# A change to a kernel

A Trainium2 kernel in Tile. Each change is traced through the code before it is run; then its result is given, and at the end why.

## The inputs

From the reference program:

~~~python
D_MODEL = 1024
BATCH = 1
SEQ = 1024
DEPTH = 2
CTX_LEN = 256
GRID_W = 64
Q_BLOCK = 128
ROPE_BASE = 10000.0
EPS = 1e-6
GQA_HEADS = 8
GQA_KV_HEADS = 2
GQA_HEAD_DIM = 64
MLA_HEADS = 8
MLA_Q_RANK = 256
MLA_KV_RANK = 128
MLA_NOPE_DIM = 64
MLA_ROPE_DIM = 32
MLA_V_DIM = 64
ATTN_WIDTH = GQA_HEADS * GQA_HEAD_DIM + MLA_HEADS * MLA_V_DIM
ATTN_SPLITS = (GQA_HEADS * GQA_HEAD_DIM, GQA_KV_HEADS * GQA_HEAD_DIM, GQA_KV_HEADS * GQA_HEAD_DIM,
               MLA_Q_RANK, MLA_KV_RANK, MLA_ROPE_DIM, ATTN_WIDTH)
ATTN_IN = (GQA_HEADS + 2 * GQA_KV_HEADS) * GQA_HEAD_DIM + MLA_Q_RANK + MLA_KV_RANK + MLA_ROPE_DIM + ATTN_WIDTH
HY_WIDTH = D_MODEL
HY_ORDER = 2
HY_SHORT = 3
HY_BANDS = 16
HY_EMB = 1 + 2 * HY_BANDS
HY_FFN = 64
HY_FAST_DECAY = 0.3
HY_SLOW_DECAY = 1.5
HY_DECAY_TARGET = 1e-2
kernel_name = "hybrid_gqa_mla_hyena_prefix_dit"
~~~

The reference program's inputs, by name, type and shape:

~~~text
x: float32 [1, 1024, 1024]
c: float32 [1, 1024]
ctx: float32 [1, 256, 1024]
c_ctx: float32 [1024]
ada_w: float32 [2, 1024, 3072]
ada_b: float32 [2, 3072]
norm_w: float32 [2, 1024]
attn_w_in: float32 [1, 1024, 2208]
attn_q_norm: float32 [1, 64]
attn_k_norm: float32 [1, 64]
mla_q_norm: float32 [1, 256]
mla_kv_norm: float32 [1, 128]
mla_w_uq: float32 [1, 256, 768]
mla_w_ukv: float32 [1, 128, 1024]
attn_w_out: float32 [1, 1024, 1024]
hy_w_in: float32 [1, 1024, 4096]
hy_conv_w: float32 [1, 3, 3072]
hy_conv_b: float32 [1, 3072]
hy_ffn_w1: float32 [1, 33, 64]
hy_ffn_b1: float32 [1, 64]
hy_ffn_w2: float32 [1, 64, 64]
hy_ffn_b2: float32 [1, 64]
hy_ffn_w3: float32 [1, 64, 4096]
hy_ffn_b3: float32 [1, 4096]
hy_freq: float32 [1, 64]
hy_skip: float32 [1, 2, 1024]
hy_w_out: float32 [1, 1024, 1024]
final_norm_w: float32 [1024]
~~~

## The kernel

This version passes the check below. Parts that the changes do not touch are left out, as marked.

~~~python
from collections import deque
from contextlib import ExitStack
import numpy as np
import concourse.bass as bass
import concourse.tile as tile
from concourse import mybir
F32 = mybir.dt.float32
F32R = mybir.dt.float32r
AF = mybir.ActivationFunctionType
ALU = mybir.AluOpType
AX = mybir.AxisListType
PSUM = bass.MemoryType.PSUM
DRAM = bass.MemoryType.DRAM
P = 128
D = 1024
T = 1024
NT = 8
# ... lines 18 to 45 left out
class Streams:
# ... lines 47 to 50 left out
    def add(self, prio, gen, delay=0.0):
# ... lines 52 to 66 left out
    def run(self):
        while self.live:
            for s in sorted(self.live, key=lambda s: s[:2]):
                if s[4] is not None and s[4]():
                    s[4] = None
                    s[3] = max(s[3], self.now)
            ok = [s for s in self.live if s[4] is None]
# ... lines 74 to 80 left out
def mm3(nc, ps, lh, ll, rh, rl, start, stop):
    nc.tensor.matmul(ps, lh, rh, start=start, stop=False)
    nc.tensor.matmul(ps, lh, rl, start=False, stop=False)
    nc.tensor.matmul(ps, ll, rh, start=False, stop=stop)
def f(ap):
    return ap.bitcast(F32)
def backbone(tc, I, out):
# ... lines 88 to 95 left out
    def nm(s):
        cnt[0] += 1
        return f"{s}_{cnt[0]}"
# ... lines 99 to 114 left out
        ps = bank(got[0])
# ... lines 116 to 121 left out
    zd = dram.tile([NT, P, T], F32, tag="zd", name="zd")
# ... lines 123 to 134 left out
    def rstd_of(pl, ssq, n, d, name):
        s = pl.tile([P, n], F32, tag="rs_s", bufs=3, name=nm(name))
        nc.scalar.activation(s, ssq, AF.Sqrt, bias=eps, scale=1.0 / d)
# ... lines 138 to 158 left out
    def ada_first(pl, who, take):
        bT = pl.tile([P, 2, NK], F32, tag="adab", bufs=1, name=nm("adab"))
        ps = psum.tile([P, 512], F32, tag="c", bufs=1, name=nm("pada"))
# ... lines 162 to 173 left out
        ps = psum.tile([P, 512], F32, tag="c", bufs=1, name=nm("pada"))
        for j in range(4):
            nc.tensor.transpose(ps[:, j * P:(j + 1) * P], row[:, j * P:(j + 1) * P], ident)
        pv = ps.rearrange("p (j i r) -> p i j r", i=4, r=32)
        yield
        for r, n_ in enumerate(who):
            modulation(n_, 0, bT, [pv[:, 2 * i:2 * i + 2, :, r] for i in range(2)])
    def modulation(n_, layer, bT, cols):
# ... lines 182 to 186 left out
        ada[n_, layer, "shift"], ada[n_, layer, "scale"] = sh, sc
    def row_product(acc, w, k):
        s_ = sc0[:, k:k + 1]
        if k:
            nc.vector.scalar_tensor_tensor(acc, w, s_, acc, ALU.mult, ALU.add)
        else:
            nc.vector.tensor_scalar(acc, w, s_, 0.0, ALU.mult, ALU.add)
    def row_T(ps, acc, c):
        for j in range(4):
            nc.tensor.matmul(ps[:, 2 * j:2 * j + 2], acc[:, j * P:(j + 1) * P], ones[:, 0:2], start=True, stop=True)
        i, k = c // 2, slice(4 * (c % 2), 4 * (c % 2) + 4)
        nc.vector.tensor_tensor(ada["l", 1, ("shift", "scale")[i]][:, k], ps[:, 0:8:2], b1T[:, i, k], ALU.add)
    def modulate_T(pl, xr, hi, lo, t0, A, S):
        n = len(xr)
        W = n * P
        for k in range(NK):
            ps = pq()
            for i, t in enumerate(xr):
                nc.tensor.transpose(ps[:, i * P:(i + 1) * P], t[:, k * P:(k + 1) * P], ident)
            hv = hi[:, k, t0:t0 + W]
            nc.scalar.activation(hv, ps[:, :W], AF.Identity, bias=S[:, k:k + 1], scale=A[:, k:k + 1])
            raw = pl.tile([P, W], F32, tag="mraw", bufs=2, name=nm("mraw"))
            nc.vector.tensor_scalar(raw, ps[:, :W], A[:, k:k + 1], S[:, k:k + 1], ALU.mult, ALU.add)
            nc.gpsimd.tensor_tensor(lo[:, k, t0:t0 + W], raw, f(hv), ALU.subtract)
    def sum_sq(pl, xt, bufs=3):
# ... lines 212 to 215 left out
    def normalise(pl, xt, bufs=3):
# ... lines 217 to 221 left out
    def qtile(s):
        return qp.tile([P, T], F32R, tag="q", bufs=16, name=nm(s))
# ... lines 224 to 232 left out
    hxl = hxp.tile([P, NK, 256], F32R, tag="hxl", name="hxl")
    ENG = {mybir.EngineType.PE, mybir.EngineType.Activation, mybir.EngineType.DVE, mybir.EngineType.Pool}
    fp_es = ExitStack()
    fp = fp_es.enter_context(pool("filt", "right"))
    craw = fp.tile([P, 2, NK], F32, tag="craw", name="craw")
# ... lines 238 to 253 stand in the diff
            return
# ... lines 255 to 275 stand in the diff
    pre_es = ExitStack()
    pre = pre_es.enter_context(pool("pre"))
    xsrcs = [src[t] for src, n in ((I["ctx"].rearrange("b (g m) d -> g m (b d)", m=P), NC),
                                   (I["x"].rearrange("b (m g) d -> g m (b d)", g=NT), NT)) for t in range(n)]
    rr = fp.tile([P, NC + NT], F32, tag="rr", name="rr")
    def modulations():
        load, take = ada_weights()
        for n in L0:
            for _ in range(n):
# ... lines 285 to 288 left out
        for t in ("shift", "scale"):
            ada["l", 1, t] = cp.tile([P, NK], F32, tag=t + "l1", name=t + "l1")
    def row_stats():
# ... lines 292 to 303 left out
        nc.scalar.activation(rr, rr, AF.Sqrt, bias=eps, scale=1.0 / D)
        nc.vector.reciprocal(rr, rr)
        yield
    def xprep():
# ... lines 308 to 315 left out
        for t in range(NC + NT):
            who, t0 = ("x", t * P) if t < NC else ("l", (t - NC) * P)
            A, Sh = ada[who, 0, "scale"], ada[who, 0, "shift"]
# ... lines 319 to 321 left out
            for k0 in (0, 4):
# ... lines 323 to 328 left out
                for i in range(4):
                    k = k0 + i
                    nc.scalar.activation(raw[:, i], ps[:, i * P:(i + 1) * P], AF.Identity, bias=Sh[:, k:k + 1], scale=A[:, k:k + 1])
# ... lines 332 to 336 left out
                for (hi, lo), r in dst:
                    nc.vector.tensor_copy(hi, r)
                    nc.gpsimd.tensor_tensor(lo, r, f(hi), ALU.subtract)
    def in_products(ps, who, t, ks):
        for k, wh, wl in ks:
            hh, hl = (x[:, k, t * P:(t + 1) * P] for x in (hxh, hxl)) if who == "x" else h0_of(k, t * P, P)
            mm3(nc, ps, hh, hl, wh, wl, k == 0, k == NK - 1)
    def pull(g, n=1):
        for _ in range(n):
# ... lines 346 to 348 left out
    with tc.manual_schedule(engines=ENG):
        mp_es = ExitStack()
        mp = mp_es.enter_context(pool("mlp", "right"))
        emb = mp.tile([33, 2, 1024], F32, tag="emb", name="emb")
        nc.sync.dma_start(emb, I["emb"])
        w1 = mp.tile([33, 64], F32, tag="w1", name="w1")
        nc.sync.dma_start(w1, I["hy_ffn_w1"][0])
        w2 = mp.tile([P, 64], F32, tag="w2", name="w2")
        vecs = mp.tile([P, 3], F32, tag="vecs", name="vecs")
        b1, fr, b2 = (vecs[:, i:i + 1] for i in range(3))
        hs = (slice(0, 64), slice(64, 128))
        nc.sync.dma_start(vecs, I["mlp_cols"])
        nc.sync.dma_start(craw, I["c2"])
        nc.sync.dma_start(w2, I["mlp_w2"])
        pull(mods)
# ... lines 364 to 371 stand in the diff
            k = mp.tile([P, 512], F32, tag="sk", bufs=2, name=nm("sk"))
            nc.vector.tensor_scalar(k, a, 1.0 / (2 * np.pi), MAGIC, ALU.mult, ALU.add)
            nc.vector.tensor_scalar(k, k, MAGIC, 0.0, ALU.subtract, ALU.add)
            for c in (C1, C2):
                nc.vector.scalar_tensor_tensor(a, k, -c, a, ALU.mult, ALU.add)
            nc.vector.tensor_scalar(a, a, PI_IN, -PI_IN, ALU.min, ALU.max)
            return a
        args, pss, decs, pws = {}, {}, {}, {}
# ... lines 380 to 400 stand in the diff
            h1 = mp.tile([P, 512], F32, tag="h1", bufs=2, name=nm("h1"))
            nc.scalar.activation(h1, args[q], AF.Sin)
            pss[q] = pq()
            for h in hs:
                nc.tensor.matmul(pss[q][h, :], w2[h, :], h1[h, :], start=True, stop=True)
# ... lines 406 to 418 stand in the diff
        hidden(0)
        taps(0)
        nc.sync.dma_start(ident, I["ident"])
        nc.sync.dma_start(nwT, I["norm_cols"])
        pull(mods, PM[3])
# ... lines 424 to 469 stand in the diff
                nc.tensor.matmul(ps[:, i * CB:(i + 1) * CB], FBk[:, 4 * uc + 2 * j + i, :], aus[p, uc][:, 2 * j + i, :],
                                 start=True, stop=True)
            return ps
        def spectra(p, uc, j, ps):
            u0 = 4 * uc + 2 * j
            tail = p == NT - 1
            if tail and u0 % 8 > 3:
                kc = fw.tile([P, 4, P], F32, tag="dec", bufs=2, name=nm("kc")).rearrange("p (h u) c -> p h u c", h=2)
            else:
                kc = fw.tile([P, 2, 2, P], F32, tag="kc", bufs=2, name=nm("kc"))
# ... lines 480 to 486 stand in the diff
        def first_half():
            for j, (who, t) in enumerate([("x", 0), ("x", 1)] + [("l", t) for t in range(5)]):
                if j > 3:
                    first_bk.append(pq())
                elif j % 2 == 0:
# ... lines 492 to 496 left out
        for n in range(N + 6):
            p, q = n // 4, n % 4
            if n == N + 1:
                for g in (mods, stats, toks):
                    assert next(g, g) is g
                pre_es.close()
            if n == W1N:
                w0 = [ckp.tile([P, KEYS], F32R if i else F32, tag=t, bufs=1, name=nm("w0"))[:, :4 * 288].rearrange("p (k n) -> p k n", k=4)
                      for i, t in enumerate(CK)]
                nc.sync.dma_start(w0[0], win[:, 0:4, 0:288])
            pb, ub = divmod(n - 6, 4)
            if 0 < n < N:
                taps(n)
            decay(n + 1)
            if n >= 6:
# ... lines 512 to 524 stand in the diff
                if (n - 5) % 4 == 0:
                    pn = pq()
                    r = (n - 5) // 4
                    nc.tensor.matmul(pn[:, :CB], ones, sums.pop(r), start=True, stop=True)
                if n - 5 < 4 * NT - 4:
                    regroup(*divmod(n - 5, 4))
                if n == N:
                    regroup(NT - 1, 0)
                if n == N + 1:
                    for uc in range(1, 4):
                        regroup(NT - 1, uc)
            if n >= 6:
                spectra(pb, ub, 1, ps1)
            if n >= 5 and n - 5 < 4 * NT and (n - 5) % 4 == 0:
# ... lines 539 to 548 stand in the diff
            if n < 12:
                pull(stats)
            if n in (11, 12):
                pull(toks)
            if 12 < n < 33:
                pull(toks, 2)
            if n == W1N + 2:
                for k in range(4):
                    nc.scalar.copy(w0[1][:, k], w0[0][:, k])
                    nc.gpsimd.tensor_tensor(w0[2][:, k], w0[0][:, k], f(w0[1][:, k]), ALU.subtract)
# ... lines 559 to 564 left out
    for _ in first_products:
# ... lines 566 to 571 left out
    space = gtp.tile([P, NK, T], F32, tag="gT", name="space")
# ... lines 573 to 594 left out
    def in_chunks():
        wp = wa_es.enter_context(pool("wa"))
        W = 320
        def load(p):
# ... lines 599 to 601 left out
            elif p < len(pieces):
                rows[p] = wp.tile([P, W], F32, tag="wr", bufs=WR, name=nm("wr"))
                w, c0, _ = chunks[ci]
                nc.sync.dma_start(rows[p][:, :w], win[:, k, c0:c0 + w])
        def split(p):
            w = chunks[pieces[p][0]][0]
            r = rows.pop(p)
# ... lines 609 to 611 left out
            nc.gpsimd.tensor_tensor(wl[:, :w], r[:, :w], f(wh[:, :w]), ALU.subtract)
# ... lines 613 to 624 left out
        for ci in range(4):
            w, _, outs = chunks[ci]
# ... lines 627 to 630 left out
            for gi, size in enumerate(SIZES[ci]):
                if (ci, gi) == (3, 1):
# ... lines 633 to 635 left out
                    for k in range(0, NK, 2):
                        nc.scalar.copy(wh[:, k:k + 2], r[:, k:k + 2])
                        nc.gpsimd.tensor_tensor(wl[:, k:k + 2], r[:, k:k + 2], f(wh[:, k:k + 2]), ALU.subtract)
                group = [tiles.popleft() for _ in range(size)]
# ... lines 640 to 642 left out
                else:
                    two = pw()
                    bk = [two[:, :512], two[:, 512:]] + [pq() for _ in range(size - 2)]
                for hf in range(2):
                    last = gi == len(SIZES[ci]) - 1 and hf == 1
                    for j, ((who, t), ps) in enumerate(zip(group, bk)):
# ... lines 649 to 652 left out
                        if hf == 1 and j:
                            for (who, t), ps in list(zip(group, bk))[0 if j == 1 else j:j + 1]:
                                for dst, c0, at, n in outs:
                                    if dst is not pC or who == "l":
# ... lines 657 to 668 left out
    def gates():
        nonlocal gT
        with pool("wg") as wp:
            wt = {}
            def load(n):
                if n < 16:
# ... lines 675 to 680 left out
                    (nc.gpsimd if n < 8 else nc.vector).tensor_tensor(wl, r, f(wh), ALU.subtract)
                    wt[n] = wh, wl
            wt[0] = box["g0"][1:]
            for n in range(16):
                hf, i = divmod(n, 8)
                load(n + 1)
                wh, wl = wt.pop(n)
                ps = pw()[:, :512]
                for k in range(NK):
                    mm3(nc, ps, wh[:, k], wl[:, k], *h0_of(k, 512 * hf, 512), k == 0, k == NK - 1)
                    if k % 2:
                        yield 1.28, 0
                if n == 0:
                    yield lambda: "rows" in done
                    gT = gtp.tile([P, NK, T], F32, tag="gT", name="gT")
# ... lines 696 to 701 left out
    def rope(rp, dst, x, n, h, C_, S_, hq):
        w = 4 * hq
        t1 = rp.tile([P, 1280], F32, tag="rt1", bufs=1, name=nm("rt1"))[:, :n * h * w].rearrange("p (t h e) -> p t h e", h=h, e=w)
        t2 = rp.tile([P, 1024], F32, tag="rt2", bufs=1, name=nm("rt2"))[:, :n * h * w].rearrange("p (t h e) -> p t h e", h=h, e=w)
        for hf in range(2):
            b_ = 2 * hq * hf
            for a_ in range(2):
                o_ = slice(b_ + a_ * hq, b_ + (a_ + 1) * hq)
                i_ = slice(b_ + (1 - a_) * hq, b_ + (2 - a_) * hq)
                nc.gpsimd.tensor_tensor(t2[:, :, :, o_], x[:, :, :, i_], S_[:, :, o_].unsqueeze(2).to_broadcast([P, n, h, hq]), ALU.mult)
        nc.vector.tensor_tensor(t1, x, C_.unsqueeze(2).to_broadcast([P, n, h, w]), ALU.mult)
        nc.vector.tensor_tensor(dst, t1, t2, ALU.add)
# ... lines 714 to 717 left out
    def elementwise():
# ... lines 719 to 753 left out
        nc.scalar.activation(rk[:, 0:20], ss[:, 0:20], AF.Sqrt, bias=eps, scale=1.0 / 64)
        nc.scalar.activation(rk[:, 20:30], ss[:, 20:30], AF.Sqrt, bias=eps, scale=1.0 / 128)
# ... lines 756 to 783 left out
        nc.scalar.activation(r2[:, 0:64], ss2[:, 0:64], AF.Sqrt, bias=eps, scale=1.0 / 64)
        nc.scalar.activation(r2[:, 64:72], ss2[:, 64:72], AF.Sqrt, bias=eps, scale=1.0 / 256)
# ... lines 786 to 801 left out
    def latents():
# ... lines 803 to 806 left out
        for t0, t1 in KB3:
            c = slice(t0 * P, t1 * P)
# ... lines 809 to 813 left out
            nc.vector.tensor_tensor(ckl[:, c], ps[:, :W], f(ckh[:, c]), ALU.subtract)
# ... lines 815 to 817 left out
        for t0, t1 in KB3:
            c = slice(t0 * P, t1 * P)
# ... lines 820 to 828 left out
    QA, QB = {}, {}
# ... lines 830 to 835 left out
        ka, kb, kc = box["K", h]
        return ka, QA[h], lambda gi, cs: [(kb, QB[h][:, cs]), (ka, QA[h][:, cs]), (kc, QA[h][:, cs])]
    mxs = {}
    def max_piece(gi, p):
        kind, h, q = groups[gi]
        K, Q, _ = keys_of(kind, h)
# ... lines 842 to 845 left out
        ps = pq()
# ... lines 847 to 853 left out
    def second_queries(gi):
        kind, h, q = groups[gi]
        if kind == 0:
            b_ = 64 * (h % 2)
# ... lines 858 to 862 left out
        ps = pq()
# ... lines 864 to 870 left out
    def stacks():
# ... lines 872 to 886 left out
        for t0, t1 in KB3:
# ... lines 888 to 893 left out
            for v in range(2):
                b_ = slice(64 * v, 64 * v + 64)
# ... lines 896 to 929 left out
    def late_rows():
# ... lines 931 to 934 left out
        accs = deque(space[:, i, :512] for i in (6, 7))
# ... lines 936 to 957 left out
        for _ in range(RL):
# ... lines 959 to 961 left out
        for layer, c in units:
            acc = accs[0]
# ... lines 964 to 1000 left out
    def attention():
        accs, pvs = {}, {}
        def pv(gi, s, PT, j):
# ... lines 1004 to 1009 left out
        def add(gi, s, PT, prev):
            eng = nc.vector if gi == 31 else nc.gpsimd
            if s == 1:
                accs[gi] = ap_.tile([P, 2, 512], F32, tag="acc", bufs=1, name=nm("acc"))
# ... lines 1014 to 1020 left out
        def add_last(gi):
            a = accs[gi]
            accs[gi] = ap_.tile([P, 512], F32, tag="acs", bufs=1, name=nm("acs"))
# ... lines 1024 to 1032 left out
        def sums(gi):
# ... lines 1034 to 1039 left out
        def gated(gi):
            ps = pvs.pop(gi)
            kind, h, q = groups[gi]
            b_ = slice(64 * (h % 2), 64 * (h % 2) + 64)
# ... lines 1044 to 1054 left out
        def scale_out(gi):
            kind, h, q = groups[gi]
            b_ = slice(64 * (h % 2), 64 * (h % 2) + 64)
# ... lines 1058 to 1060 left out
        for gi, (kind, h, q) in enumerate(groups):
# ... lines 1062 to 1067 left out
            for s in range(5):
# ... lines 1069 to 1089 left out
                PT = ap_.tile([P, 2, 512], F32, tag="PT", bufs=5, name=nm("PT"))
# ... lines 1091 to 1136 left out
        ka, kb, kc = box["K", h]
# ... lines 1138 to 1157 left out
    def mla_prep():
# ... lines 1159 to 1191 left out
        def nope(pr):
            wh, wl = box["nw"]
            for hf in range(2):
                ps = mm_uq(wh, wl, hf)
                c = slice(hf * 512, hf * 512 + 512)
                for i in range(2):
                    b_ = slice(64 * i, 64 * i + 64)
                    A, B = QA[2 * pr + i], QB[2 * pr + i]
# ... lines 1200 to 1228 left out
        def pe_out(j, hs):
            for hf in range(2):
                c = slice(hf * 512, hf * 512 + 512)
                ph_, pl2 = box["pe", j, hf]
                for h in hs:
                    s_ = slice(32 * h, 32 * h + 32)
                    A, B = QA[4 * j + h], QB[4 * j + h]
# ... lines 1236 to 1378 left out
        ps = pq()
# ... lines 1380 to 1431 left out
    SA, SB, GAP = 2, 3, 6
# ... lines 1433 to 1441 left out
        left, jobs = set(due), []
# ... lines 1443 to 1466 left out
    FA, IA, zt = [], [], {}
    def tables():
# ... lines 1469 to 1477 left out
        FB = yp.tile([P, 16, P], F32, tag="FB", name="FB")
        GB = yp.tile([P, 16, P], F32, tag="GB", name="GB")
# ... lines 1480 to 1549 left out
    def conv(o, b):
        Kv = Kd[o, b].rearrange("(k p) (u c) -> p k u c", k=2, c=P)
        B = {}
        Ks, A1s = {}, {}
        ad, bd = (dram.tile([16, P, P], F32, tag=n_, bufs=2, name=nm(n_)) for n_ in ("ad", "bd"))
        def first(q, p):
            aT = yp.tile([P, 4, P], F32, tag="caT", bufs=2, name=nm("caT"))
# ... lines 1557 to 1566 left out
        def kernel_load(uc):
            us = slice(4 * uc, 4 * uc + 4)
            if uc == 0:
                B["skp"] = yp.tile([P, P], F32, tag="skp", bufs=2, name=nm("skp"))
                nc.sync.dma_start(B["skp"], I["hy_skip"][0, o, b * P:(b + 1) * P].partition_broadcast(P))
            K = yp.tile([P, 2, 4, P], F32, tag="K", bufs=2, name=nm("K"))
            for h in range(2):
                nc.sync.dma_start(K[64 * h:64 * h + 64], Kv[:, :, us, :])
            if uc == 0:
# ... lines 1576 to 1578 left out
            nc.gpsimd.tensor_tensor(K[:, 0], K[:, 0], B["skp"].unsqueeze(1).to_broadcast([P, 4, P]), ALU.add)
            Ks[uc] = K
        def spectrum(uc):
            K, au = Ks.pop(uc), B["au", uc // 2]
            ps = pq()
            for i in range(4):
                nc.tensor.matmul(ps[:, i * P:(i + 1) * P], FB[:, 4 * uc + i, :], au[:, 4 * (uc % 2) + i, :], start=True, stop=True)
            pv = ps.rearrange("p (u c) -> p u c", c=P)
            B_ = yp.tile([P, 4, P], F32, tag="cB", bufs=2, name=nm("cB"))
            nc.vector.scalar_tensor_tensor(B_[0:64], pv[64:128], -1.0, K[64:128, 1], ALU.mult, ALU.mult)
            nc.vector.tensor_tensor(B_[64:128], pv[0:64], K[0:64, 1], ALU.mult)
            A1 = yp.tile([P, 4, P], F32, tag="cA", bufs=2, name=nm("cA"))
            nc.vector.tensor_tensor(A1, pv, K[:, 0], ALU.mult)
            nc.vector.tensor_tensor(A1, A1, B_, ALU.add)
            A1s[uc] = A1
        def back(uc):
            if uc % 2 == 0:
                B["bT"] = yp.tile([P, 8, P], F32, tag="cbT", bufs=1, name=nm("cbT"))
            bT = B["bT"]
            A1 = A1s.pop(uc)
            ps = pq()
            for i in range(4):
                nc.tensor.matmul(ps[:, i * P:(i + 1) * P], GB[:, 4 * uc + i, :], A1[:, i, :], start=True, stop=True)
            u_ = uc % 2 * 4
            nc.scalar.copy(bT[:, u_:u_ + 4, :], ps.rearrange("p (u c) -> p u c", c=P))
            if uc % 2:
                h = slice(4 * uc - 4, 4 * uc + 4)
# ... lines 1606 to 1610 left out
        def split_back(q):
            for p in range(2):
                ih, il = B["ib", q, p] = [yp.tile([P, 4, P], F32R, tag="ci" + x, bufs=2, name=nm("ci" + x)) for x in "hl"]
                r = spare[:, 4 * p:4 * p + 4]
                nc.scalar.copy(ih, r)
                nc.vector.tensor_tensor(il, r, f(ih), ALU.subtract)
        def last(q):
            ps = pq()
            t = slice(4 * q, 4 * q + 4)
            for p in range(2):
                ih, il = (x.rearrange("p g c -> p (g c)") for x in B["ib", q, p])
                mm3(nc, ps, IA[0][:, p], IA[1][:, p], ih, il, p == 0, p == 1)
            pv = ps.rearrange("p (g c) -> p g c", c=P)
            if o == 1:
                nc.scalar.copy(Y_[:, t, :], pv)
                return
            nc.vector.tensor_tensor(Y_[:, t, :], pv, U1_[:, t, :], ALU.mult)
            if q == 0:
                zt[1, b] = [yp.tile([P, T], F32R, tag="z1" + x, bufs=1, name=nm("z1" + x)) for x in "hl"]
            zh, zl = (z[:, 512 * q:512 * q + 512].rearrange("p (g c) -> p g c", c=P) for z in zt[1, b])
            nc.scalar.copy(zh, Y_[:, t, :])
            nc.gpsimd.tensor_tensor(zl, Y_[:, t, :], f(zh), ALU.subtract)
        def end(q):
# ... lines 1634 to 1637 left out
            c = slice(q * 512, q * 512 + 512)
# ... lines 1639 to 1644 left out
        for i in range(4):
            at(s_ + i, lambda i=i: first(i // 2, i % 2))
# ... lines 1647 to 1660 left out
    def split_z(b, q):
        if b not in zs:
            zs[b] = ([yp.tile([P, T], F32R, tag="z1" + x, bufs=1, name=nm("z6")) for x in "hl"] if b == NZ else
                     [yp.tile([P, 8, P], F32R, tag="cau", bufs=2, name=nm("z7")).rearrange("p u c -> p (u c)") for _ in range(2)])
        z, c = zs[b], slice(512 * q, 512 * q + 512)
        nc.scalar.copy(z[0][:, c], U2_[b % 4][:, c])
        nc.vector.tensor_tensor(z[1][:, c], U2_[b % 4][:, c], f(z[0][:, c]), ALU.subtract)
        if q == 1:
            done.add(("zs", b))
    for _, o, b in convs:
        conv(o, b)
    raws, X = [], []
    gb1 = junk = fw = None
    def fin_tiles():
        nonlocal gb1, junk, fw
        raws.extend([U_[0], U_[1]] + [yp.tile([P, T], F32, tag="z0" + x, bufs=1, name=nm("wr")) for x in "hl"] + [U2_[0], U2_[1]])
        gb1 = junk = U1_.rearrange("p g c -> p (g c)")
        fw = raws[4]
# ... lines 1679 to 1688 left out
    def w_parts(k):
        wh, wl = (h1p.tile([P, D], F32R, tag=f"h1{n_}{k}", name=nm("wo")) for n_ in "hl")
        nc.scalar.copy(wh, raws[k % 6])
        (nc.vector, nc.gpsimd)[k % 2].tensor_tensor(wl, raws[k % 6], f(wh), ALU.subtract)
# ... lines 1693 to 1697 left out
    def z_split(t):
        r, zh, zl = (k3(w[t % 2])[:, :NZ] for w in W_)
        nc.scalar.copy(zh, f(r))
        nc.vector.tensor_tensor(zl, f(r), f(zh), ALU.subtract)
# ... lines 1702 to 1704 left out
    def products(t, ks):
        if t not in pss:
            ps = None if t in (4, NT - 1) else pw()
            ps_of[t] = ps
            pss[t] = [pq() if ps is None else ps[:, 512 * hf:512 * hf + 512] for hf in range(2)]
# ... lines 1710 to 1712 left out
        halves = [(hf, k) for hf in range(2) for k in ks] if t == NT - 1 else [(hf, k) for k in ks for hf in range(2)]
        for n, (hf, k) in enumerate(halves):
            c = slice(hf * 512, hf * 512 + 512)
            a, b = (zh[:, k], zl[:, k]) if k < NZ else (z[:, t * P:(t + 1) * P] for z in zs[k])
            mm3(nc, pss[t][hf], a, b, wo2[k][0][:, c], wo2[k][1][:, c], k == ks[0] and (k == 0 or t in part), close and k == ks[-1])
# ... lines 1718 to 1721 left out
        if close and t < NT - 1:
            banks_ = pss.pop(t)
            tail(t, banks_ if ps_of[t] is None else ps_of[t], None, whole)
    def tail(t, ps, hf=None, whole=True):
        x2 = X[t % 5]
        cs = slice(None) if hf is None else slice(512 * hf, 512 * hf + 512)
        tn = now[0] + 1
        if isinstance(ps, list):
            for h in range(2):
                c = slice(512 * h, 512 * h + 512)
# ... lines 1732 to 1734 left out
        def square():
            ss = ssl[:, hf:hf + 1] if hf is not None else yp.tile([P, 1], F32, tag="ssq", bufs=4, name=nm("ssq"))
# ... lines 1737 to 1743 left out
            if hf is None:
                at(now[0] + 1, lambda: scale(r))
            else:
                scale(r)
        def scale(r):
            for c in ((slice(0, 512), slice(512, 1024)) if hf == 1 else (slice(None),)):
                nc.vector.scalar_tensor_tensor(x2[:, c], x2[:, c], r, fw[:, c], ALU.mult, ALU.mult)
# ... lines 1751 to 1769 left out
    at(-7, lambda: W_.extend([qtile(n_) for _ in range(2)] for n_ in ("wr", "wh")), lambda: w_load(0), lambda: w_load(1))
    at(-6, lambda: W_.append([qtile("wl") for _ in range(2)]))
# ... lines 1772 to 1789 left out
    def final():
# ... lines 1791 to 1793 left out
        at(now[0] + 4, lambda: nc.sync.dma_start(fw, I["final_norm_w"].partition_broadcast(P)))
# ... lines 1795 to 1815 left out
    with tc.manual_schedule(engines=ENG):
        for work in (out_proj, projections, final):
            for _ in work():
                for fn in plan.pop(now[0], ()):
# ... lines 1820 to 1828 left out
def stack_q(nc, ps, A, B, c):
    nc.scalar.copy(A[0:64, c], ps[0:64])
    nc.scalar.copy(B[64:128, c], ps[64:128])
    nc.vector.tensor_tensor(A[64:128, c], ps[0:64], f(A[0:64, c]), ALU.subtract)
    nc.vector.tensor_tensor(B[0:64, c], ps[64:128], f(B[64:128, c]), ALU.subtract)
def constants():
    W = lambda num, den: np.exp(-2j * np.pi * (np.asarray(num) % den) / den)
    def stage_a(nt2):
        t2 = np.arange(nt2)
        F_ = np.zeros((nt2, 16, 2))
        F_[:, 0, 0] = 1.0
        F_[:, 0, 1] = W(t2 * 16, 32).real
        for u in range(1, 16):
            w = W(t2 * u, 32)
            F_[:, u, 0], F_[:, u, 1] = w.real, w.imag
        return F_
    FA = np.zeros((P, 2, P))
    F_ = stage_a(16)
# ... lines 1847 to 1858 stand in the diff
    for u in range(1, 16):
        for k1 in range(64):
            w = W(t1 * (u + 32 * k1), 2048)
            B[u, :, 0, 0, k1], B[u, :, 1, 0, k1] = w.real, -w.imag
            B[u, :, 0, 1, k1], B[u, :, 1, 1, k1] = w.imag, w.real
# ... lines 1864 to 1866 left out
    for k1 in range(32):
        w = W(t1 * 32 * k1, 2048)
        B[0, :, 0, 0, k1], B[0, :, 0, 1, k1] = w.real, w.imag
# ... lines 1870 to 1872 left out
        B[0, :, 1, 0, 32 + k1], B[0, :, 1, 1, 32 + k1] = w.real, w.imag
        G[0, 0, 32 + k1, :, 1], G[0, 1, 32 + k1, :, 1] = 2 * w.real, 2 * w.imag
    B[0, :, 0, 1, 0] = W(t1 * 1024, 2048).real
    G[0, 1, 0, :, 0] = W(t1 * 1024, 2048).real
    FB = np.zeros((P, 16, P))
    FBk = np.zeros((P, 16, P))
    GB = np.zeros((P, 16, P))
    for p in range(2):
        for t in range(64):
# ... lines 1882 to 1889 stand in the diff
        if u == 0:
            a = np.stack([np.ones(16), W(t2 * 16, 32).real])
        else:
            w = np.conj(W(t2 * u, 32))
# ... lines 1894 to 1916 stand in the diff
        inv = (np.float32(10000.0) ** (-np.arange(q, dtype=np.float32) / np.float32(q))).astype(np.float32)
        c, s = [], []
        for ax in (pos // 64, pos % 64):
            a = (ax[..., None].astype(np.float32) * inv).astype(np.float64)
            c += [np.cos(a), np.cos(a)]
            s += [-np.sin(a), np.sin(a)]
# ... lines 1923 to 1929 stand in the diff
             ident=np.eye(P))
    return {k: np.ascontiguousarray(v, dtype=np.float32) for k, v in r.items()}
_RAW = ["x", "ctx", "ada_w", "ada_b", "attn_q_norm", "attn_k_norm",
        "mla_q_norm", "mla_kv_norm", "attn_w_out", "hy_w_in", "hy_conv_w", "hy_conv_b", "hy_ffn_w1",
        "hy_skip", "hy_w_out", "final_norm_w"]
def arrays_of(inputs):
    a = {k: np.ascontiguousarray(inputs[k]) for k in _RAW}
    wq = np.asarray(inputs["mla_w_uq"])[0].reshape(256, 8, 96)
    pe = wq[:, :, 64:].reshape(256, 8, 2, 2, 8)
    a["w_uq"] = np.ascontiguousarray(np.concatenate(
        [wq[:, :, :64].reshape(256, 512), pe.reshape(256, 256), pe[:, :, :, ::-1].reshape(256, 256)], axis=1))
    wi = np.asarray(inputs["attn_w_in"])[0]
    a["w_in"] = np.ascontiguousarray(np.concatenate([wi[:, i:j] for i, j in (
        (512, 768), (1152, 1184), (1024, 1152), (768, 896), (896, 1024), (0, 512), (1184, 2208))], axis=1))
    wk = np.asarray(inputs["mla_w_ukv"])[0].reshape(128, 8, 128)
    a["w_ukv"] = np.ascontiguousarray(np.concatenate([wk[:, :, :64].reshape(128, 512), wk[:, :, 64:].reshape(128, 512)], axis=1))
    col = lambda v: np.asarray(v).reshape(-1, P).T
    both = lambda v: np.concatenate([np.asarray(v)] * 2, axis=0)
    a["c2"] = np.ascontiguousarray(np.stack([np.asarray(inputs[n]).reshape(P, NK) for n in ("c", "c_ctx")], axis=1))
    a["norm_cols"] = np.ascontiguousarray(np.stack([col(v) for v in np.asarray(inputs["norm_w"])], axis=1))
    a["ada_cols"] = np.ascontiguousarray(np.stack([np.stack([col(v[i * D:(i + 1) * D]) for i in range(2)], axis=1)
                                                   for v in np.asarray(inputs["ada_b"])]))
# ... lines 1952 to 1958 stand in the diff
    import concourse.bacc as bacc
    from concourse.bass_utils import run_bass_kernel_spmd
    nc = bacc.Bacc("TRN2", target_bir_lowering=False, num_devices=1)
    arrays, aps = {}, {}
    for name, a in arrays_of(inputs).items():
# ... lines 1964 to 1970 left out
~~~

## The check

Each version is built for the chip and then run in the instruction-level simulator with its race detector on. The run must end, and the outputs must be finite and agree with the reference within bounds. A version can fail by a data race, a semaphore race, a deadlock, NaN or inf, wrong values, a read of memory that it has not written, or a refusal by the build. The simulator fills memory that was never written with NaN and refuses most reads of bytes that still belong to an earlier tile. Tile gives a tile its slot at its first write; tiles of one tag take their slots in the order in which the code first writes them, while other ready work may be reordered; a deadlock over slots is found when the kernel is built.

## Change 1, to the kernel above

~~~diff
--- before.py
+++ after.py
@@ -238,16 +238,17 @@
     sT = fp.tile([P, NK, 32], F32, tag="sT", name="sT")
     nc.vector.memset(sT, 0.0)
     nwT = cp.tile([P, 2, NK], F32, tag="nwT", name="nwT")
-    Hh = fp.tile([P, 16, P], F32R, tag="Hh", name="Hh")
-    Hl = fp.tile([P, 16, P], F32R, tag="Hl", name="Hl")
-    ind = fp.tile([P, P], F32R, tag="ind", name="ind")
-    FKc = fp.tile([P, P], F32, tag="FK", name="FKc")
+    HA = fp.tile([P, 2, NT, P], F32R, tag="HA", name="HA")
+    HB = fp.tile([P, 2, NT, P], F32R, tag="HB", name="HB")
+    FKc = fp.tile([P, 2, P], F32, tag="FK", name="FKc")
     FBk = fp.tile([P, 16, P], F32, tag="FBk", name="FBk")
     tng = fp.tile([P, 16], F32, tag="tng", name="tng")
     CB = 256
-    b4s = [fp.tile([P, CB], F32R, tag=f"b4{i}", name=f"b4{i}") for i in range(2)]
-    for b4 in b4s:
-        nc.vector.memset(f(b4), 0.0)
+    WB = [fp.tile([P, 2, CB], F32R, tag=f"WB{i}", name=f"WB{i}") for i in range(2)]
+    for w in WB:
+        nc.vector.memset(f(w), 0.0)
+    nc.vector.memset(f(HB[64:128, 0]), 1.0)
+    nc.vector.memset(f(HB[0:64, 1]), 1.0)
     coef = {}
     def coefs(p):
         if p >= NT:
@@ -255,21 +256,24 @@
         c = slice(p * P, p * P + P)
         w3r = fp.tile([P, CB], F32, tag="w3r", bufs=1, name=nm("w3r"))
         nc.sync.dma_start(w3r, I["w3"][p])
-        b3r = fp.tile([2, CB], F32, tag="b3r", bufs=1, name=nm("b3r"))
-        nc.sync.dma_start(b3r, I["b3"][p])
+        b3r = fp.tile([P, CB], F32, tag="b3r", bufs=1, name=nm("b3r"))
+        nc.sync.dma_start(b3r[0:P:64], I["b3"][p])
         dl = fp.tile([P, P], F32, tag="dlt", bufs=2, name=nm("dlt"))
         nc.sync.dma_start(dl, I["absd"][c].partition_broadcast(P))
         coef[p] = [w3r, b3r, dl]
     def split_coefs(p):
         w3r, b3r, dl = coef[p]
-        w3h = fp.tile([P, CB], F32R, tag="w3h", bufs=2, name=nm("w3h"))
-        w3l = fp.tile([P, CB], F32R, tag="w3l", bufs=2, name=nm("w3l"))
-        nc.scalar.copy(w3h, w3r)
-        nc.gpsimd.tensor_tensor(w3l, w3r, f(w3h), ALU.subtract)
-        b4 = b4s[p % 2]
-        nc.scalar.copy(b4[0:2], b3r)
-        nc.vector.tensor_tensor(b4[32:34], b3r, f(b4[0:2]), ALU.subtract)
-        coef[p] = w3h, w3l, b4, dl
+        wa = fp.tile([P, 2, CB], F32R, tag="WA", bufs=2, name=nm("WA"))
+        wb = WB[p % 2]
+        for i in range(2):
+            a = slice(64 * i, 64 * i + 64)
+            for h in (a, slice(64 - 64 * i, 128 - 64 * i)):
+                nc.scalar.copy(wa[h, i], w3r[a])
+            nc.gpsimd.tensor_tensor(wb[a, i], w3r[a], f(wa[a, i]), ALU.subtract)
+            b_ = 64 * (1 - i)
+            nc.scalar.copy(wb[b_:b_ + 1, i], b3r[b_:b_ + 1])
+            nc.vector.tensor_tensor(wb[b_ + 32:b_ + 33, i], b3r[b_:b_ + 1], f(wb[b_:b_ + 1, i]), ALU.subtract)
+        coef[p] = wa, wb, dl
     ck_es = ExitStack()
     win = I["w_in"].rearrange("(k p) n -> p k n", p=P)
     ckp = ck_es.enter_context(pool("ck"))
@@ -364,8 +368,6 @@
         for i in range(2):
             nc.scalar.activation(sT[:, :, i], craw[:, i, :], AF.Silu)
         nc.scalar.activation(sc0, craw[:, 0, :], AF.Silu)
-        Hr = mp.tile([P, 16, P], F32, tag="Hr", name="Hr")
-        nc.gpsimd.memset(Hr, 0.0)
         def sin_arg(ps, b_):
             a = mp.tile([P, 512], F32, tag="sa", bufs=2, name=nm("sa"))
             nc.vector.tensor_scalar(a, ps, b_, fr, ALU.add, ALU.mult)
@@ -380,21 +382,19 @@
         steps = [(p, gq) for p in range(NT) for gq in range(3, -1, -1)]
         def taps(n):
             p, gq = steps[n]
-            w3h, w3l, b4, _ = coef[p]
+            wa, wb, _ = coef[p]
             pws[n] = pw()
             for i in range(4):
-                g = 4 * gq + i
+                d, g = i // 2, 2 * gq + i % 2
                 pv = pws[n][:, i * CB:(i + 1) * CB]
-                nc.tensor.matmul(pv, ind, b4, start=True, stop=False)
-                mm3(nc, pv, Hh[:, g], Hl[:, g], w3h, w3l, False, True)
+                nc.tensor.matmul(pv, HA[:, d, g], wa[:, d], start=True, stop=False)
+                nc.tensor.matmul(pv, HB[:, d, g], wb[:, d], start=False, stop=True)
         for q in (1, 0):
             ps = pq()
             for h in range(2):
                 nc.tensor.matmul(ps[64 * h:64 * h + 64, :], w1, emb[:, h, q * 512:(q + 1) * 512], start=True, stop=True)
             args[q] = sin_arg(ps, b1)
         coefs(0)
-        indr = mp.tile([P, P], F32, tag="indr", name="indr")
-        nc.sync.dma_start(indr, I["ind"])
         nc.sync.dma_start(tng, I["tneg"])
         pull(mods, 1 + PM[0])
         for q in (1, 0):
@@ -406,13 +406,14 @@
             pull(mods, PM[2 - q])
         nc.sync.dma_start(FKc, I["FK"])
         def hidden(q):
-            c = slice(8 * q, 8 * q + 8)
-            for h in hs:
-                nc.scalar.activation(Hr[h, c, h], args[q][h, :].rearrange("p (g m) -> p g m", m=64), AF.Sin)
-            nc.scalar.copy(Hh[:, c], Hr[:, c])
-            (nc.vector, nc.gpsimd)[q].tensor_tensor(Hl[:, c], Hr[:, c], f(Hh[:, c]), ALU.subtract)
+            c = slice(4 * q, 4 * q + 4)
+            a = args[q].rearrange("p (g m) -> p g m", m=P)
+            nc.scalar.activation(a, a, AF.Sin)
+            for d, h in enumerate(hs):
+                nc.scalar.copy(HA[h, d, c], a[h])
+                nc.gpsimd.tensor_copy(HB[h, d, c], HA[h, d, c])
+                nc.vector.tensor_tensor(HA[hs[1 - d], d, c], a[h], f(HA[h, d, c]), ALU.subtract)
         args[1] = sin_arg(pss[1], b2)
-        nc.scalar.copy(ind, indr)
         split_coefs(0)
         args[0] = sin_arg(pss[0], b2)
         hidden(1)
@@ -424,46 +425,57 @@
         mp_es.close()
         fw_es = ExitStack()
         fw = fw_es.enter_context(pool("filtw", "right"))
-        aTs, accs, sums, rns, kns, aus = {}, {}, {}, {}, {}, {}
+        aTs, accs, sums, rns, kns, sds, aus = {}, {}, {}, {}, {}, {}, {}
         def decay(n):
             if n < len(steps):
                 p, gq = steps[n]
                 decs[n] = fw.tile([P, 4, P], F32, tag="dec", bufs=2, name=nm("dec"))
                 for j in range(4):
-                    nc.scalar.activation(decs[n][:, j], coef[p][-1], AF.Exp, scale=tng[:, 4 * gq + j:4 * gq + j + 1])
+                    t = j // 2 * NT + 2 * gq + j % 2
+                    nc.scalar.activation(decs[n][:, j], coef[p][-1], AF.Exp, scale=tng[:, t:t + 1])
         def decayed(n):
             kns[n] = fw.tile([P, 1024], F32, tag="kern", bufs=KB, name=nm("kern"))
             v = "p (g o c) -> p g o c"
             nc.vector.tensor_tensor(kns[n].rearrange(v, g=4, o=2), pws.pop(n).rearrange(v, g=4, o=2),
                                     decs.pop(n).unsqueeze(2).to_broadcast([P, 4, 2, P]), ALU.mult)
-        def norms(n):
+        def norms(n, i):
             p, gq = steps[n]
-            if gq == 3:
-                accs[p] = fw.tile([P, 512], F32, tag="kacc", bufs=1, name=nm("kacc"))
-            for i in range(2):
-                ab = accs[p] if gq == 3 and i == 0 else fw.tile([P, 512], F32, tag="kabs", bufs=2, name=nm("kabs"))
-                nc.scalar.activation(ab, kns[n][:, 512 * i:512 * i + 512], AF.Abs)
-                if ab is not accs[p]:
-                    nc.gpsimd.tensor_tensor(accs[p], accs[p], ab, ALU.add)
-            if gq == 0:
-                acc = accs.pop(p)
-                sums[p] = fw.tile([P, CB], F32, tag="ksum", bufs=1, name=nm("ksum"))
-                nc.gpsimd.tensor_tensor(sums[p], acc[:, :CB], acc[:, CB:], ALU.add)
+            first = gq == 3 and i == 0
+            if first:
+                accs[p] = fw.tile([P, CB], F32, tag="kacc", bufs=2, name=nm("kacc"))
+            acc = accs[p]
+            if i == 2:
+                k = ab = kns[n][:, 512:]
+            else:
+                k = kns[n][:, CB * i:CB * i + CB]
+                ab = acc if first else fw.tile([P, CB], F32, tag="kabs", bufs=1, name=nm("kabs"))
+            nc.scalar.activation(ab, k, AF.Abs)
+            if not first:
+                for c in range(0, 512 if i == 2 else CB, CB):
+                    nc.gpsimd.tensor_tensor(acc, acc, ab[:, c:c + CB], ALU.add)
+            if gq == 0 and i == 2:
+                sums[p] = accs.pop(p)
+        def halves(n):
+            a, b = kns[n][:, :512], kns[n][:, 512:]
+            t = fw.tile([P, 512], F32, tag="sum", bufs=1, name=nm("sum"))
+            nc.vector.tensor_tensor(t, a, b, ALU.add)
+            nc.vector.tensor_tensor(a, a, b, ALU.subtract)
+            sds[n] = t, a
         def first_stage(n, j):
             p, gq = steps[n]
             if p not in aTs:
-                aTs[p] = fw.tile([P, 16, CB], F32, tag="aT", bufs=2, name=nm("aT"))
+                aTs[p] = fw.tile([P, 2, NT, CB], F32, tag="aT", bufs=2, name=nm("aT"))
             ps = pq()
-            nc.tensor.matmul(ps, FKc, kns[n][:, j * 512:(j + 1) * 512], start=True, stop=True)
-            g = 4 * gq + 2 * j
-            nc.scalar.copy(aTs[p][:, g:g + 2, :], ps.rearrange("p (g c) -> p g c", c=CB))
+            nc.tensor.matmul(ps, FKc[:, j], sds[n][j], start=True, stop=True)
+            nc.scalar.copy(aTs[p][:, j, 2 * gq:2 * gq + 2, :], ps.rearrange("p (g c) -> p g c", c=CB))
         def regroup(p, uc):
             late = p == NT - 1 and uc > 1
             aus[p, uc] = fw.tile([P, 4, CB] if not late else [P, 4 * CB], F32, tag="kern" if late else "au", bufs=KB if late else 2, name=nm("au"))
             if late:
                 aus[p, uc] = aus[p, uc].rearrange("p (i c) -> p i c", c=CB)
             for i in range(4):
-                nc.sync.dma_start(aus[p, uc][:, i, :], aTs[p][32 * i + uc:32 * i + 32:4, :, :])
+                r = i // 2 * 4 + uc
+                nc.sync.dma_start(aus[p, uc][:, i, :], aTs[p][r:P:8, i % 2, :, :])
         def second_stage(p, uc, j):
             ps = pq()
             for i in range(2):
@@ -480,7 +492,6 @@
             nc.vector.tensor_tensor(kc.rearrange("p h u c -> p u h c"), ps.rearrange("p (u h c) -> p u h c", h=2, c=P),
                                     rns[p].rearrange("p (h c) -> p h c", c=P).unsqueeze(1).to_broadcast([P, 2, 2, P]), ALU.mult)
             (nc.scalar if tail else nc.sync).dma_start(Kd[:, p, :, u0 * P:(u0 + 2) * P].rearrange("h p f -> p h f"), kc.rearrange("p h u c -> p h (u c)"))
-        coefs(1)
         decay(0)
         N = len(steps)
         first_bk = []
@@ -512,13 +523,18 @@
                 ps0 = second_stage(pb, ub, 0)
             if n < N:
                 decayed(n)
+                norms(n, 0)
             if n >= 6:
                 spectra(pb, ub, 0, ps0)
             if 0 < n <= N:
                 first_stage(n - 1, 0)
+            if n < N:
+                norms(n, 1)
+            if 0 < n <= N:
                 first_stage(n - 1, 1)
             if n < N:
-                norms(n)
+                halves(n)
+                norms(n, 2)
             if n >= 6:
                 ps1 = second_stage(pb, ub, 1)
             if n >= 5 and n - 5 < 4 * NT:
@@ -539,10 +555,10 @@
                 rns[r] = fw.tile([P, CB], F32, tag="rn", bufs=1, name=nm("rn"))
                 nc.vector.reciprocal(rns[r], pn[:, :CB])
             if n < N:
-                if q == 1 and p + 1 < NT:
+                if q == 0 and p + 1 < NT:
+                    coefs(p + 1)
+                if q == 2 and p + 1 < NT:
                     split_coefs(p + 1)
-                if q == 2 and p + 2 < NT:
-                    coefs(p + 2)
             if n == 2:
                 nc.sync.dma_start(FBk, I["FBk"])
             pull(mods)
@@ -1847,12 +1863,14 @@
     for j in range(8):
         for t2 in range(16):
             FA[j + 8 * t2, :, j * 16 + np.arange(16)] = F_[t2]
-    FK = np.zeros((P, P))
-    F_ = stage_a(32)
-    for j in range(4):
-        for t2 in range(32):
+    FK = np.zeros((P, 2, P))
+    F_ = stage_a(16)
+    h = np.arange(8)
+    for j in range(8):
+        for t2 in range(16):
             for p in range(2):
-                FK[j + 4 * t2, (np.arange(16) % 4 * 8 + p * 4 + j) * 4 + np.arange(16) // 4] = F_[t2, :, p]
+                for e in range(2):
+                    FK[j + 8 * t2, e, (p * 8 + j) * 8 + h % 2 * 4 + h // 2] = F_[t2, 2 * h + e, p]
     t1 = np.arange(64)
     B = np.zeros((16, 64, 2, 2, 64))
     G = np.zeros((16, 2, 64, 64, 2))
@@ -1882,8 +1900,8 @@
             g, j = t % 8, t // 8
             FB[(g // 4 * 8 + p * 4 + g % 4) * 8 + j] = B[:, t, p].reshape(16, P)
             GB[:, :, (g // 4 * 8 + p * 4 + g % 4) * 8 + j] = G[:, :, :, t, p].transpose(1, 2, 0).reshape(P, 16)
-            g, j = t % 16, t // 16
-            FBk[(p * 4 + j) * 16 + g] = B[:, t, p].reshape(16, P)
+            g, j = t % 8, t // 8
+            FBk[(p * 8 + j) * 8 + g] = B[:, t, p].reshape(16, P)
     IA = np.zeros((P, 2, P))
     t2 = np.arange(16)
     for u in range(16):
@@ -1894,23 +1912,18 @@
             a = np.stack([2 * w.real, -2 * w.imag])
         for j in range(8):
             IA[j * 16 + u][:, j + 8 * t2] = a / 2048
-    g, m = np.meshgrid(np.arange(16), np.arange(P), indexing="ij")
-    n = g + 16 * m
-    tok = np.where(n < 1024, n, (2048 - n) % 1024)
+    d, g, m = np.meshgrid(np.arange(2), np.arange(8), np.arange(P), indexing="ij")
+    n = g + 8 * m
+    tok = np.where(d == 0, n, (1024 - n) % 1024)
     t = np.linspace(0.0, 1.0, 1024).astype(np.float32)
     w = np.float32(2.0 * np.pi / 1024) * np.arange(1024, dtype=np.float32)
     bands = np.linspace(1e-4, 15.0, 16).astype(np.float32)
     ang = (w[:, None] * bands).astype(np.float32).astype(np.float64)
     emb = np.concatenate([t[:, None].astype(np.float64), np.cos(ang), -np.sin(ang)], axis=1)
-    tneg = np.where(n == 1024, -1e30, -t[tok].astype(np.float64)).T
-    e = emb[tok]
-    emb2 = np.stack([e[:, :64].reshape(1024, 33), e[:, 64:].reshape(1024, 33)]).transpose(2, 0, 1)
+    tneg = np.where((d == 1) & (n == 0), -1e30, -t[tok].astype(np.float64)).reshape(16, P).T
+    emb2 = emb[tok].reshape(2, 1024, 33).transpose(2, 0, 1)
     lo, hi = np.log(1e-2) / 1.5, np.log(1e-2) / 0.3
     absd = np.abs(np.linspace(lo, hi, 1024))
-    ind = np.zeros((P, P))
-    for b in (0, 32):
-        ind[b, :64] = 1.0
-        ind[b + 1, 64:] = 1.0
     pos = (np.arange(8)[:, None] + 8 * np.arange(P)[None, :])
     def rope(dim):
         q = dim // 4
@@ -1923,7 +1936,7 @@
         return np.concatenate(c, -1), np.concatenate(s, -1)
     cA, sA = rope(64)
     cK, sK = rope(32)
-    r = dict(FA=FA, FK=FK, FB=FB, FBk=FBk, GB=GB, IA=IA, emb=emb2, tneg=tneg, absd=absd, ind=ind,
+    r = dict(FA=FA, FK=FK, FB=FB, FBk=FBk, GB=GB, IA=IA, emb=emb2, tneg=tneg, absd=absd,
              cosA=cA.transpose(1, 0, 2), sinA=sA.transpose(1, 0, 2),
              cosK=cK.transpose(1, 0, 2), sinK=sK.transpose(1, 0, 2),
              cosM=np.tile(cK.reshape(1024, 32).T, (4, 1)), sinM=np.tile(sK.reshape(1024, 32).T, (4, 1)),
@@ -1952,7 +1965,7 @@
     a["mlp_cols"] = np.ascontiguousarray(np.stack([both(np.asarray(inputs[n])[0]) for n in ("hy_ffn_b1", "hy_freq", "hy_ffn_b2")], axis=1))
     a["mlp_w2"] = both(np.asarray(inputs["hy_ffn_w2"])[0])
     a["w3"] = np.ascontiguousarray(np.asarray(inputs["hy_ffn_w3"])[0].reshape(64, 2, 2, NT, P).transpose(3, 2, 0, 1, 4).reshape(NT, P, 2 * P))
-    a["b3"] = np.ascontiguousarray(np.asarray(inputs["hy_ffn_b3"])[0].reshape(2, 2, NT, P).transpose(2, 1, 0, 3).reshape(NT, 2, 2 * P))
+    a["b3"] = np.ascontiguousarray(np.asarray(inputs["hy_ffn_b3"])[0].reshape(2, 2, NT, P).transpose(2, 1, 0, 3)[:, ::-1].reshape(NT, 2, 2 * P))
     a.update(constants())
     return a
 def kernel(**inputs):
~~~

### Trace

1. The diff, hunk by hunk.
- Pool `fp`: `Hh`, `Hl`, `ind` and `b4s` go. `HA` and `HB` ([P,2,8,P]) and `WB0/WB1` ([P,2,256]) come, with memsets. `FKc` becomes [P,2,P].
- `coefs` and `split_coefs`: `b3r` has 128 partitions with rows 0 and 64 loaded; tag `WA` has 2 slots; `WB` rows are written.
- `Hr` and `indr` go. `taps` issues two matmuls per 256 columns. `hidden` fills `HA` and `HB`.
- `decay` uses other `tng` columns. `norms(n, i)` uses `kacc` 2 and `kabs` 1. `halves` uses `sum` 1. `first_stage`, `aT` and `regroup` are reindexed.
- The loop order of `norms`, `halves` and `coefs` moves; `coefs(1)` leaves the prologue.
- The constants `FK`, `FBk`, `tneg`, `emb` and the `b3` order change; `ind` goes.

2. Do the two matmuls give the same taps? For d=0, `HA[0:64,0]` is the high part of the sine and `HA[64:128,0]` its low part. `wa[:,0]` holds the high part of `w3r[0:64]` in both halves, since `h` is (0:64, then 64:128). That gives hi·wh + lo·wh. `HB[0:64,0]` is hi against `wb[0:64,0]` = wl. `HB[64:128,0]` is 1.0 against `wb[64]`, `wb[96]` and zeros. For d=1, `a` is 64:128, the second `h` is 0:64 and `b_` is 0, so bias rows are 0 and 32 against `HB[0:64,1]` = 1.0. All four terms are present in both directions.

3. Which bias row belongs to which direction? The host takes `[:, ::-1]`, so row 0 is direction 1 and row 1 is direction 0. The DMA puts them at partitions 0 and 64. i=0 reads `b3r[64:65]`, direction 0; i=1 reads `b3r[0:1]`, direction 1. The reversal matches, and no unloaded row of `b3r` is read.

4. Operand rules. `wb[b_+32:b_+33, i]` starts at 96 or 32 with one partition. Its inputs `b3r[b_]` and `wb[b_]` share a quadrant. In `hidden`, VectorE reads `a[h]` and `HA[h]` from one start and writes the other half, as `stack_q` does. GpSimd works in place by partition (`HB[h]` from `HA[h]`, `wb[a]` from `w3r[a]`), which suits cores that own 16 partitions each. No GpSimd operand is in PSUM. `HB` reads an F32R tile without `f()`; no printed line rules on that, and input and output dtypes are equal.

5. Are all bytes of the matmul operands written? `HB[64:128,0]` and `HB[0:64,1]` come from the memsets, the other halves from `hidden(1)` (g 4 to 7) and `hidden(0)` (g 0 to 3). `taps(0)` has gq=3, hence g 6 and 7, after both calls. `WB` is memset whole, then rows overwritten; rows outside stay zero when a slot is reused for p+2, since the same rows are rewritten.

6. PSUM groups in `taps`: i=0 and i=1 share one 2 KiB bank. Could the second `start=True` spoil the first? The Trainium skill's PSUM page says `first_mm` clears bits across the bank, not data. Group i=0 has already issued its `stop=True` matmul, and matmuls complete in program order. No open sum is cut.

7. Positions. n = g + 8m, m = j + 8·t2, with d adding 1024. `emb2` has columns g·128+m per direction, so q covers g 4q to 4q+3, matching `c` in `hidden`. Old index 1024+n gave (2048−1024−n)%1024, equal to the new (1024−n)%1024. `tneg` column is d·8+g; `decay` uses `j // 2 * NT + 2 * gq + j % 2`, the order of `taps`. The zeroed tap is d=1, n=0, old n=1024.

8. Transform. The full stage index is t2+16d, and W(16·d·u, 32) = (−1)^(ud): even u takes the sum, odd u the difference. Slot u=0, p=1 is frequency 16, also even. `sds[n] = t, a` with `FKc[:, j]` gives j=0 sum, j=1 difference. FK columns are p·64 + j·8 + (h%2)·4 + h//2 for u = 2h+e.

9. `regroup`: `r = i // 2 * 4 + uc` gives h%2 = i//2 and h//2 = uc, with e = i%2; u = 2(2uc + i//2) + i%2 = 4uc + i. For uc=3, i=3: r=7, h=7, e=1, u=15. Source shape is 16×8×256, destination 128×256, equal counts. Destination row is (p·8+j)·8+g, exactly the new `FBk` index with t = g+8j. `second_stage` still reads slot 4uc+2j+i.

10. Does the in-place work destroy taps before the norm? In iteration n: `decayed`, `norms(n,0)` and `norms(n,1)` read columns 0 to 511; then `halves` reads both and overwrites the first half; then `norms(n,2)` takes Abs in place of the second half. Twice 256 columns are added in i=2. At n=0, i=0 writes `kacc`; i=1, then i=2 add. `first_stage` reads `t` and `a` only, not the Abs half. Tile orders these by access history.

11. Slots. `sum` has one: t(n−1) is read by `first_stage(n-1,0)` in iteration n, ahead of `halves(n)`. `kabs` has one: the next Abs waits for an earlier GpSimd add. `kacc` has two: `sums[0]` is set at n=3 and read at n=5; p=1 starts at n=4, p=2 at n=8. Last: p=7 starts at 28, is read at 33. Every wait points to an instruction written earlier, so no cycle forms here.

12. Coefficients. n=0 runs `coefs(1)`, n=2 `split_coefs(1)`, n=3 `decay(4)`, n=4 `taps(4)`. `w3r` slot 1 was last read by `split_coefs(0)` before the loop. Middle, p=3: load at 12, split at 14, first use at 15. Last, p=6: load at 24, split at 26. `WA` of p+1 replaces p−1, whose last taps came at 4p−1. `dlt` of p−1 was last read by the decay issued at 4p−2.

13. Space. `fp`: −0.5 (`ind`) +0.5 (`FK`) +2 KiB (`WB`), with `WA` equal to the old `w3h/w3l`. `fw`: `kabs` −3, `ksum` −1, `sum` +2, `kacc` 0, so −2 KiB. `mp` loses 8.5 KiB. Neither phase grows.

14. Weighing. The removed waits go with `Hr` and `indr`, which have no reader left in the printed lines. Riskiest is the in-place reuse of `kns[n]`; the order `norms(n, 1)`, `halves(n)`, `norms(n, 2)` closes it. The index chain closes at u = 4uc+i. What remains is builder behaviour over the F32R copy. The forecast is a pass.

Verdict before the run: it passes the check (chance of passing: 85 in 100).

### Result

The version passed the check. It also gave the right result on a Trainium2 chip.

## Why change 1 passed

A near version was refused by the build:

~~~text
ValueError: Not enough space for pool "filtw" with 63 kb per partition, max_allocated=0 in MemoryType.SB. There was 61.21875 kb per partition left
  Pool allocated at kernel.py:426
  line 1977, in kernel: backbone(tc, aps, o)
  line 1839, in backbone: es.close()
~~~

From that version to this one (the hunks that bear on the fault; 2 others are left out):

~~~diff
--- before.py
+++ after.py
@@ -255,5 +255,5 @@
             return
         c = slice(p * P, p * P + P)
-        w3r = fp.tile([P, 2, CB], F32, tag="w3r", bufs=1, name=nm("w3r"))
+        w3r = fp.tile([P, CB], F32, tag="w3r", bufs=1, name=nm("w3r"))
         nc.sync.dma_start(w3r, I["w3"][p])
         b3r = fp.tile([P, CB], F32, tag="b3r", bufs=1, name=nm("b3r"))
@@ -265,9 +265,10 @@
         w3r, b3r, dl = coef[p]
         wa = fp.tile([P, 2, CB], F32R, tag="WA", bufs=2, name=nm("WA"))
-        nc.scalar.copy(wa, w3r)
         wb = WB[p % 2]
         for i in range(2):
             a = slice(64 * i, 64 * i + 64)
-            nc.gpsimd.tensor_tensor(wb[a, i], w3r[a, i], f(wa[a, i]), ALU.subtract)
+            for h in (a, slice(64 - 64 * i, 128 - 64 * i)):
+                nc.scalar.copy(wa[h, i], w3r[a])
+            nc.gpsimd.tensor_tensor(wb[a, i], w3r[a], f(wa[a, i]), ALU.subtract)
             b_ = 64 * (1 - i)
             nc.scalar.copy(wb[b_:b_ + 1, i], b3r[b_:b_ + 1])
@@ -438,21 +439,20 @@
             nc.vector.tensor_tensor(kns[n].rearrange(v, g=4, o=2), pws.pop(n).rearrange(v, g=4, o=2),
                                     decs.pop(n).unsqueeze(2).to_broadcast([P, 4, 2, P]), ALU.mult)
-        def norms(n):
+        def norms(n, i):
             p, gq = steps[n]
-            if gq == 3:
+            first = gq == 3 and i == 0
+            if first:
                 accs[p] = fw.tile([P, CB], F32, tag="kacc", bufs=2, name=nm("kacc"))
             acc = accs[p]
-            for i in range(2):
-                k = kns[n][:, 512 * i:512 * i + 512]
-                ab = k if i else fw.tile([P, 512], F32, tag="kabs", bufs=1, name=nm("kabs"))
-                if i:
-                    halves(n)
-                nc.scalar.activation(ab, k, AF.Abs)
-                if gq == 3 and i == 0:
-                    nc.gpsimd.tensor_tensor(acc, ab[:, :CB], ab[:, CB:], ALU.add)
-                else:
-                    for c in range(2):
-                        nc.gpsimd.tensor_tensor(acc, acc, ab[:, c * CB:c * CB + CB], ALU.add)
-            if gq == 0:
+            if i == 2:
+                k = ab = kns[n][:, 512:]
+            else:
+                k = kns[n][:, CB * i:CB * i + CB]
+                ab = acc if first else fw.tile([P, CB], F32, tag="kabs", bufs=1, name=nm("kabs"))
+            nc.scalar.activation(ab, k, AF.Abs)
+            if not first:
+                for c in range(0, 512 if i == 2 else CB, CB):
+                    nc.gpsimd.tensor_tensor(acc, acc, ab[:, c:c + CB], ALU.add)
+            if gq == 0 and i == 2:
                 sums[p] = accs.pop(p)
         def halves(n):
~~~

The tight place was SBUF space while `fw`, the pool "filtw", is open beside `fp`. The message gives 63 kb wanted and 61.21875 kb left.

Two lines that differ close the gap. `w3r = fp.tile([P, CB], F32, tag="w3r", bufs=1, ...)` holds 256 × 4 bytes, 1 KiB per partition; the near version's `[P, 2, CB]` held 2 KiB, so 1 KiB more is left. The `kabs` tile is `[P, CB]`, 1 KiB, where the near version had `[P, 512]`, 2 KiB, so the pool needs 1 KiB less. That makes 62 KiB wanted against 62.21875 left, a margin of 224 bytes. These totals are derived from the message, not printed by a run.

Either change alone would still fail: 63 against 62.21875, or 62 against 61.21875 (not run).

The smaller tiles need other lines. With `w3r` unduplicated, the loop over `h` copies each half of it into both halves of `wa`. With 256-column `kabs`, `norms(n, i)` takes the first 512 columns in two pieces and the second half in place.

The deciding rule, that a pool must fit in the bytes left, comes from the message.

The trace in hindsight. The forecast was right. Step 13 decided it: `fp` grows by 2 KiB (`WB` +2, `ind` −0.5, `FK` +0.5) and `fw` shrinks by 2 KiB (`kabs` −3, `ksum` −1, `sum` +2), so the pair needs what the passing kernel needed. The recount agrees. It did not form the total, whose margin, worked out from the near version's message and the two changed tiles, is 224 bytes, and step 14 ranked the in-place reuse of `kns[n]` above it.



The result settles the doubt left in steps 4 and 14 about `nc.gpsimd.tensor_copy(HB[h, d, c], HA[h, d, c])` reading F32R without `f()`: the build accepted it. The right result also bears out the index chain of steps 7 to 9. No second fault was named.

To carry over. When a change trades tiles between two pools open together, add for each tag its largest tile's bytes times its `bufs` in both pools: here one 1 KiB saving in `fp` and one in `fw` were both needed.
